# A change to a kernel

A Trainium2 kernel in raw Bass. Each change is traced through the code before it is run; then its result is given, and at the end why.

## The inputs

From the reference program:

~~~python
D_MODEL = 1024
BATCH = 1
SEQ = 512
DEPTH = 1
CHUNK = 64
Q_BLOCK = 128
MLA_HEADS = 8
MLA_NOPE = 64
MLA_ROPE = 32
MLA_QK = MLA_NOPE + MLA_ROPE
MLA_V = 64
Q_LORA = 256
KV_LORA = 128
ROPE_BASE = 10000.0
CA_HEADS = 8
CA_HEAD_DIM = 64
LEFT_CHUNKS = 8
BAND = (LEFT_CHUNKS + 1) * CHUNK
MAX_REL = 256
MLA_WIDTH = MLA_HEADS * MLA_V
CA_WIDTH = CA_HEADS * CA_HEAD_DIM
IN_WIDTHS = (Q_LORA, KV_LORA, MLA_ROPE, CA_WIDTH, CA_WIDTH, CA_WIDTH, D_MODEL, D_MODEL)
IN_WIDTH = Q_LORA + KV_LORA + MLA_ROPE + 3 * CA_WIDTH + 2 * D_MODEL
N_GROUPS = 4
EXPERTS_PER_GROUP = 8
N_EXPERTS = N_GROUPS * EXPERTS_PER_GROUP
TOP_K = 2
EXPERT_FF = 256
NORM_EPS = 1e-6
NEG_INF = -1e30
N_MOD = 6
D_MIX = 2 * D_MODEL
D_ATT = D_MIX // 2
ATT_HEAD_DIM = 64
ATT_HEADS = D_ATT // ATT_HEAD_DIM
ATT_STEPS = 128
DILATIONS = (1, 4, 16)
D_SSM = D_MIX - D_ATT
SSM_HEAD_DIM = 64
SSM_HEADS = D_SSM // SSM_HEAD_DIM
SSM_GROUPS = 2
SSM_STATE = 128
CONV_WIDTH = 4
CHUNK_2 = 128
NORM_EPS_2 = 1e-5
def setup_inputs(seed=0):
    out = dict(first_inputs(seed))
    for name, value in second_inputs(seed + 1).items():
        if name != "x":
            out[name + "_2"] = value
    return out
def setup_inputs(seed=0):
    import zlib
    import numpy as np
    out = dict(_drawn_inputs(seed))
    spreads = {}
    factors = {'g_mix': 3.245,
     'g_q': 8.0,
     'g_kv': 3.425,
     'b_re': 11.138,
     'conv_b_2': 3.549,
     'ln_b_2': 2.675,
     'b_rg': 5.2,
     'g_ffn': 2.872}
    for name, (base, spread) in spreads.items():
        noise = np.random.default_rng([zlib.crc32(name.encode()), seed]).standard_normal(out[name].shape)
        drawn = base * np.exp(spread * noise) if base else spread * noise
        out[name] = __import__('jax').numpy.asarray(drawn.astype(out[name].dtype))
    for name, factor in factors.items():
        out[name] = (out[name] * factor).astype(out[name].dtype)
    return out
~~~

## The kernel

This version passes the check below. Parts that the changes do not touch are left out, as marked.

~~~python
from contextlib import ExitStack
import numpy as np
import concourse.bass as bass
from concourse import mybir
F32 = mybir.dt.float32
F32R = mybir.dt.float32r
I32 = mybir.dt.int32
ALU = mybir.AluOpType
ACT = mybir.ActivationFunctionType
AX_X = mybir.AxisListType.X
P = 128
T = 512
TT = T // P
D = 1024
KT = D // P
RING = 8
# ... lines 17 to 20 left out
N_EXP, SLOTS = 32, 64
# ... lines 22 to 30 left out
OUT_ORDER = [(0, 0), (0, 1)] + [(i, s) for i in range(1, KT) for s in (1, 0)]
ALPHA = 2.0 ** 0.25
# ... lines 33 to 39 stand in the diff
V_NAMES = [("c", 8), ("b_ada", 48), ("g_mix", 8), ("g_ffn", 8), ("g_final", 8), ("g_q", 2), ("g_kv", 1),
           ("conv_w", 48), ("conv_b", 12), ("att_g", 8), ("ssm_g", 8), ("ln_g", 8), ("ln_b", 8),
# ... lines 42 to 53 left out
def build(nc, xT_d, vec_d, rows_d, pos_d, rel_d, wr_d, wdt_d, pre_d, moe_d, post_d, out_d):
    ctx = ExitStack()
    with ctx:
        def sb(name, shape, dt=F32):
            return ctx.enter_context(nc.sbuf_tensor(name, shape, dt))
        def sem(name):
            return ctx.enter_context(nc.semaphore(name))
# ... lines 61 to 64 left out
        ring, ring_r = region("ring", [P, PAIR_TILES, D])
        RA = sb("RA", [P, KT, T])
        RB, RBr = region("RB", [P, KT, T])
        RC, RCr = region("RC", [P, KT, T])
        RD, RDr = region("RD", [P, KT, T])
        RE, REr = region("RE", [P, KT, T])
        RF, RFr = region("RF", [P, KT, T])
        RG, RGr = region("RG", [P, KT, T])
        RH, RHr = region("RH", [P, KT, T])
        SB = sb("SB", [P, 2, T])
        PQ = sb("PQ", [P, 4, T])
        PB, SQ = PQ[:, 0:2, :], PQ[:, 2:4, :]
# ... lines 77 to 81 left out
        ones = sb("ones", [P, P])
# ... lines 83 to 85 left out
        small = sb("small", [P, 256])
# ... lines 87 to 92 left out
        ps = [ctx.enter_context(nc.psum_tensor(f"ps{i}", [P, T], F32)) for i in range(8)]
        ext_d = nc.dram_tensor("ext_scratch", [HG, 640], F32, kind="Internal").ap()
        exp_d = nc.dram_tensor("expert_rows", [ZERO_ROW + P, D], F32, kind="Internal").ap()
        mod = small[:, 8:56]
# ... lines 97 to 105 left out
        aneg = small[:, 120:136]
        tok_w = small[:, 144:152].rearrange("p (j t) -> p j t", j=2)
        tok_row = small[:, 152:160].bitcast(I32)
        slot_w = small[:, 160:162]
        strip_sum = small[:, 180:196]
# ... lines 111 to 117 stand in the diff
        def ada_mods(g, at):
            return at.rearrange("p (j b) -> p j b", b=4)
        def nmax(n, s):
            i = 140 + n % 2 * 2 + s
            return small[:, i:i + 1]
# ... lines 123 to 126 left out
            return tile[:, pair % 2 * 8:pair % 2 * 8 + 8]
        def probs(n):
# ... lines 129 to 134 stand in the diff
        cosT, sinT = PB[:, 0, :], PB[:, 1, :]
        qlT, kvT, krT = RH[:, 0:2, :], RH[:, 2, :], RH[:, 3, :]
        qnT, kvnT = RH[:, 4:6, :], RH[:, 6, :]
        qbT, kbT = RC[:, 0:4, :], RC[:, 4:8, :]
        vb, va = RF[:, 0:4, :], RF[:, 4:8, :]
# ... lines 140 to 184 left out
        w_ada = [sem(f"w_ada{n}") for n in range(3)]
# ... lines 186 to 199 left out
        w_late = [sem(f"w_late{n}") for n in range(RING - 4)]
        w_hi = sem("w_hi")
        w_split = sem("w_split")
        half_used = sem("half_used")
        ada_full = sem("ada_full")
        ada_ev = sem("ada_ev")
        ada_done = sem("ada_done")
        x_hi = sem("x_hi")
        x_lo = sem("x_lo")
        h_lo = sem("h_lo")
# ... lines 210 to 224 left out
        sq_ready = sem("sq_ready")
        sq_used = sem("sq_used")
# ... lines 227 to 229 left out
        acc = sem("acc")
        ev = [sem("ev0"), sem("ev1")]
# ... lines 232 to 268 left out
        ang_ok = sem("ang_ok")
        pos_in = sem("pos_in")
# ... lines 271 to 276 stand in the diff
        yd_full = sem("yd_full")
        yo_full = sem("yo_full")
# ... lines 279 to 301 left out
        mod_h = sem("mod_h")
# ... lines 303 to 310 left out
        def V(name, i=0, n=1):
            return vec[:, V_AT[name] + i:V_AT[name] + i + n]
        M_S1, M_G, M_O, M_Q2, M_XBC, M_Z, M_OUT = 0, 16, 40, 48, 72, 84, 100
        def home(m):
            return (m % 4) if m < M_Q2 else (m - M_Q2) % RING
        def part(m):
            return ring_r[:, RING + m % 4, :]
        def remainder(m):
            return ring_r[:, home(m), :]
        def pair_of(tile, k):
            return ring_r[:, tile:tile + 2, k * P:(k + 1) * P]
# ... lines 322 to 330 left out
        def arrival(m):
            if m < M_Q2:
                return w_in[m % 4], 16 * (m // 4 + 1), ring[:, home(m), :]
            n = m - M_Q2
            if n % RING < 4:
                return w_in[n % RING], 16 * (n // RING + 1 + M_Q2 // 4), ring[:, home(m), :]
            return w_late[n % RING - 4], 16 * (n // RING + 1), ring[:, home(m), :]
        def used(m):
            if M_V <= m < M_G:
                return acc, PE_V[(m - M_V) // 2] + 2
            if M_V2 <= m < M_XBC:
                return acc, PE_Q2 + 16 + (m - M_V2) // 2 * 2 + 2
            if M_Z <= m < M_OUT:
                return acc, z_tile(m - M_Z) + 1
            for first, e in ((M_XBC, PE_XBC), (M_Q2, PE_Q2), (M_O, PE_O)):
# ... lines 346 to 351 left out
        M_V, M_V2 = M_S1 + 12, M_Q2 + 16
# ... lines 353 to 381 left out
        def gu_done(p, n_over=0):
            return consumed(gu_at(p) + 3, n_over)
        def dn_done(p, n_over=0):
            return consumed(dn_at(p) + 1, n_over)
        def chunk_tiles(c):
            if c == 2:
                return RH[:, :, :].rearrange("p (t a) c -> p t (a c)", t=4)
            a = 8 if c == 1 else 4
            return ring[:, a:a + 4, :]
        def chunk_landed(c):
            if c in (1, 2):
                return w_ada[c], 16
            return w_ada[0], (16 if c == 0 else 32 * (c - 2))
        Z_BEHIND = 10
        PE_S1 = 0
        PE_U = PE_S1 + 14
        PE_V = (PE_S1 + 12, PE_U + 16)
        PE_OT = PE_V[1] + 2
        PE_O = PE_OT
        PE_H = PE_O + 8
        PE_Q2 = PE_H + 8
        PE_OT2 = PE_Q2 + 24
# ... lines 404 to 411 left out
        assert all(e % 2 == 0 for e in (PE_U, PE_OT, PE_O, PE_H, PE_Q2, PE_OT2, PE_XBC, PE_Z0, PE_YT, PE_ZB))
        def bank(e):
            if PE_XT <= e < PE_BT:
# ... lines 415 to 420 stand in the diff
                return PE_Z0
            return PE_ZA + i - 1 if i < Z_BEHIND else PE_ZB + i - Z_BEHIND
        def half(ap, h):
            return ap[(h % 2) * 64:(h % 2) * 64 + 64, h // 2, :]
        bias_hc = ring[:, 4:8, :].rearrange("p a (b c) -> p (a b) c", b=2)
# ... lines 426 to 441 left out
        ST_H1, ST_Q, ST_KV, ST_H2 = 0, 8, 10, 11
# ... lines 443 to 446 left out
        def _(sp):
            sp.dma_start(vec[:, :], vec_d).then_inc(c_in, 16)
            sp.dma_start(rows[:, :], rows_d.partition_broadcast(P)).then_inc(c_in, 16)
            def load_chunk(c):
# ... lines 451 to 458 stand in the diff
                    n = 17 + 3 * (2 * (c - 4) + b)
                    sp.dma_start(ring[:, 4 + 2 * b:6 + 2 * b, :],
                                 pre_d[n:n + 2].rearrange("t p d -> p t d")).then_inc(w_ada[0], 16)
            def load_tile(m):
# ... lines 463 to 476 stand in the diff
                if i % 2:
                    load_chunk(3 + i // 2)
            sp.wait_ge(ada_full, 10)
            sp.dma_start(ring[:, 4:7, :], pre_d[64:67].rearrange("t p d -> p t d")).then_inc(w_u, 16)
# ... lines 481 to 498 left out
            sp.wait_ge(acc, PE_O + 6)
            load_pair(4)
            load_pair(5)
            sp.wait_ge(acc, PE_O + KT)
            load_pair(6)
            load_pair(7)
            sp.wait_ge(ada_full, 12)
            load_pair(8)
            load_pair(9)
            sp.wait_ge(sq_used, ST_H2 + KT)
            load_pair(10)
            sp.wait_ge(acc, PE_H + 8)
# ... lines 511 to 516 left out
            with sp.Fori(0, n_over) as q:
                at = sp.value_load(units[0:1, 1, bass.ds(q, 1)], min_val=0, max_val=N_EXP - 1)
                for j in range(PAIR_LOADS):
                    if j % 2 == 0:
                        sp.wait_ge(moe_used, N_CUT + j // 2 + 1 - PASS + q * PASS)
                    sp.dma_start(moe_tile(j // 2)[:, j % 2 * D:j % 2 * D + D],
                                 moe_d[bass.ds(at * PAIR_LOADS + j, 1)].squeeze(0)).then_inc(w_moe[j // 2], 16)
# ... lines 524 to 529 left out
            for n in range(N_POST):
# ... lines 531 to 534 left out
                else:
                    sp.wait_ge(*used(M_Q2 + n - RING))
                sp.dma_start(ring[:, n % RING, :], post_d[stored_post(n)]).then_inc(arrival(M_Q2 + n)[0], 16)
            for k in range(KT):
                sp.wait_ge(fin_ok, k + 1)
                sp.dma_start(out_d[k * P:(k + 1) * P, :], RC[:, k, :]).then_inc(out_done, 16)
            sp.wait_ge(out_done, 16 * KT)
        @block.tensor
        def _(pe):
            mm = nc.tensor.matmul
            e_state = [0]
            def free_bank(e):
                assert e == e_state[0], (e, e_state[0])
                e_state[0] += 1
                if PE_Q2 + 4 <= e < PE_OT2:
                    pe.wait_ge(ev[e % 2], e // 2 - 1)
                elif PE_XT <= e < PE_BT:
                    if e >= PE_XT + 6:
                        b = e - PE_XT - 6
# ... lines 554 to 560 stand in the diff
                k_n = free or KT
                for k in range(k_n):
                    last = mm(bank(e)[:, :], w[:, k * P:(k + 1) * P], x(k), start=(k == 0), stop=(k == k_n - 1))
                last.then_inc(acc, 1)
            def split_tile(out, m, x, first=True, last=True, ready=None, n_k=KT):
                xh, xl = x
                pe.wait_ge(w_split, m + 1)
                for k in range(n_k):
                    if ready:
                        pe.wait_ge(*ready(k))
# ... lines 571 to 575 left out
            def split_column(e, m, x, ready=None):
                free_bank(e)
                split_tile(bank(e)[:, :], m, x, ready=ready).then_inc(acc, 1)
            def split_two(e, m, x, ready, between=None):
# ... lines 580 to 590 stand in the diff
                        last = mm(out, remainder(m + i)[:, w], xh(k), start=False, stop=(k == KT - 1))
                        if k == KT - 1:
                            last.then_inc(acc, 1)
                    if between:
                        between(k)
            def two(hi, lo):
                return (lambda k: hi[:, k, :]), (lambda k: lo[:, k, :])
            def split_pair_tok(e, m, x):
                xh, xl = x
                pe.wait_ge(w_split, m + 2)
                for t in range(TT):
# ... lines 602 to 610 left out
                    if t % 2:
                        last.then_inc(acc, 1)
            def stats(at, n, b, ks=None):
                for k in ks or range(n):
                    pe.wait_ge(sq_ready, at + k + 1)
                    mm(ps[b][:, :], ones[:, :], SQ[:, (at + k) % 2, :], start=(k == 0),
                       stop=(k == n - 1)).then_inc(sq_used, 1)
            def stats_summed(at, n, b):
                pe.wait_ge(sq_used, at + n - 2)
                mm(ps[b][:, :], ones[:, :], SQ[:, 1, :], start=True, stop=False).then_inc(sq_used, 1)
# ... lines 621 to 637 stand in the diff
                n = len(ADA_GROUPS[group])
                for m in range(4):
                    last = mm(ps[b][:, m * n:m * n + n], ada_rows[group][:, m * P:(m + 1) * P], strip_sum[:, 0:n],
                              start=True, stop=True)
                last.then_inc(ada_done, 1)
            def hT(k):
                return RB[:, k, :]
            def attend(groups):
# ... lines 646 to 648 left out
                def scores(n):
# ... lines 650 to 653 left out
                    if n in (2 * NPU, 2 * NPU + 1):
                        pe.wait_ge(ev[0], PE_OT2 // 2 + n % 2 - 1)
                        pe.wait_ge(ev[1], PE_OT2 // 2 + n % 2 - 1)
# ... lines 657 to 708 left out
                        spread(n // TT - 1)
                spread(last_n // TT - 1)
# ... lines 711 to 726 stand in the diff
                    stats(ST_Q, 2, 2)
# ... lines 728 to 734 stand in the diff
                    for i, (a, b) in enumerate(((0, 0), (0, 1), (1, 0))):
                        last = mm(bank(e)[:, :], w[a], x[b], start=(n == i == 0), stop=(n == len(pairs) - 1 and i == 2))
                last.then_inc(acc, 1)
# ... lines 738 to 760 left out
            for i in range(KT):
# ... lines 762 to 765 left out
                for s in range(2):
                    split_tile(ps[b + s][:, :], m + s, two(RBr, RGr)).then_inc(g_used, 1)
                pe.wait_ge(w_split, m + 3)
                for s in range(2):
                    for k in range(4 * s, 4 * s + 4):
# ... lines 771 to 776 left out
                        last = mm(out, remainder(m + 2)[:, w], REr[:, k, :], start=False, stop=(k % 4 == 3))
                last.then_inc(g_used, 1)
            pe.wait_ge(g_done, KT - 1)
            for i in range(KT):
                split_column(PE_O + i, M_O + i, two(RDr, RHr), ready=(lambda k: (g_done, k + 1)) if i == 0 else None)
# ... lines 782 to 788 stand in the diff
                pe.wait_ge(h_ok, k + 1)
# ... lines 790 to 796 left out
            for i in range(KT):
# ... lines 798 to 808 left out
                last.then_inc(acc, 1)
# ... lines 810 to 816 left out
            pe.wait_ge(ev[0], PE_Q2 // 2)
            pe.wait_ge(ev[1], PE_Q2 // 2)
# ... lines 819 to 830 left out
            def gate_up(p, at, unit, buf, gathered, q=0):
                for s in range(4):
                    pe.wait_ge(x_ev, gathered + s + 1)
                    pe.wait_ge(*moe_landed(at + s, q))
# ... lines 835 to 879 left out
            def down(p, at, q=0):
                pe.wait_ge(ht_ev, p + 1 + q)
                for f in range(2):
                    pe.wait_ge(*moe_landed(at + f, q))
# ... lines 884 to 1092 left out
            for i in range(KT):
# ... lines 1094 to 1097 left out
                for last in range(2):
# ... lines 1099 to 1104 left out
                    ready = None
                    if i == 0:
                        ready = (lambda k: (s_lo, k + 1)) if s else (lambda k: (x_lo, 16 + k + 1))
# ... lines 1108 to 1165 left out
        def _(act):
            A = nc.scalar.activation
            links = [0]
            def link(ins):
                links[0] += 1
                ins.then_inc(act_c, 1)
                act.wait_ge(act_c, links[0])
            def evict(e, what):
                pairs, scale = what
                act.wait_ge(acc, e + 1)
# ... lines 1176 to 1178 left out
            def norm(idx, at, n, b, src, ready, eps):
                for k in range(n):
                    ready(k)
                    if at + k >= 2:
                        act.wait_ge(sq_used, at + k - 1)
                    A(SQ[:, (at + k) % 2, :], src(k), ACT.Square).then_inc(sq_ready, 1)
                root(idx, at, n, b, eps)
            def square(at, k, src):
                act.wait_ge(sq_used, at + max(k - 1, 0))
                A(SQ[:, 0 if k else 1, :], src, ACT.Square).then_inc(sq_ready, 1)
            def root(idx, at, n, b, eps):
                act.wait_ge(sq_used, at + n)
# ... lines 1191 to 1194 left out
            def hi(m):
                s, count, tile = arrival(m)
                act.wait_ge(s, count)
                if m >= 4:
                    act.wait_ge(*used(m - 4))
                A(part(m), tile, ACT.Copy).then_inc(w_hi, 1)
            def attend(groups, before_last=None):
# ... lines 1202 to 1212 left out
                def evict_o(pair):
                    act.wait_ge(pv_done, TT * (pair + 1))
                    A(OT_DST[pair // PAIRS][:, pair % PAIRS, :], ps[6][:, :], ACT.Copy).then_inc(o_raw, 1)
                def evict_pt(n):
# ... lines 1217 to 1220 left out
                    A(turned_probs(n)[:, 1, 0:w], ps[5][:, 0:w], ACT.Copy).then_inc(pt_ready[1], 1)
# ... lines 1222 to 1237 left out
            act.wait_ge(c_in, 32)
            act.wait_ge(consts, 1)
# ... lines 1240 to 1246 stand in the diff
            hi(0)
# ... lines 1248 to 1261 stand in the diff
                    norm(1, ST_Q, 2, 2, lambda k: qlT[:, k, :], lambda k: None, eps1)
                if i == 9:
# ... lines 1264 to 1266 left out
            for k in range(3):
                A(RHr[:, k, :], RH[:, 4 + k, :], ACT.Copy).then_inc(u_hi, 1)
            act.wait_ge(w_u, 16)
            for j in range(2):
# ... lines 1271 to 1282 stand in the diff
            attend((0, 1))
            act.wait_ge(pt_full, 2 * NU)
            act.wait_ge(s_full, 2 * NU)
            for k in range(KT):
                act.wait_ge(o_ready, PAIRS + k + 1 if k < PAIRS else 2 * PAIRS)
                A(blocks(REr[:, k, :]), heads_out(k), ACT.Copy).then_inc(oab_hi, 1)
            for i in range(KT):
# ... lines 1290 to 1297 left out
                A(PB[:, i % 2, :], ps[b + 1][:, :], ACT.Tanh, scale=0.5).then_inc(g_tanh, 1)
# ... lines 1299 to 1310 left out
            for i in range(KT):
                e = PE_H + i
                t, feat = i // 2, slice(i % 2 * T, i % 2 * T + T)
                act.wait_ge(acc, e + 1)
                A(h2_hi[:, t, feat], bank(e)[:, :], ACT.Copy, scale=rinv_c[:, t:t + 1])
                A(h2_raw[:, t, feat], bank(e)[:, :], ACT.Copy, scale=rinv_c[:, t:t + 1]).then_inc(ev[i % 2], 1)
# ... lines 1317 to 1323 left out
            def turned_hidden(p, used_at, q=0):
# ... lines 1325 to 1327 left out
                A(hidT[:, p % 2, :, :], ps[2 + p % 2][:, 0:256].rearrange("p (f s) -> p f s", f=2),
                  ACT.Copy).then_inc(ht_ev, 1)
            def downs(p, used_at, q=0, rows=P):
# ... lines 1331 to 1333 left out
                A(Z[0:rows, p % 2, 0:T], ps[4][0:rows, :], ACT.Copy).then_inc(z_ev, 1)
                act.wait_ge(moe_used, used_at)
                A(Z[0:rows, p % 2, T:D], ps[5][0:rows, :], ACT.Copy).then_inc(z_ev, 1)
# ... lines 1337 to 1365 left out
            def weighted(t):
                act.wait_ge(g_in[t], 32)
                A(top_rows[0][:, t, :], top_rows[0][:, t, :], ACT.Copy, scale=tok_w[:, 0, t:t + 1]).then_inc(yw_ok, 1)
            def downs_split(p, used_at, q):
                u = p - last_p
                act.wait_ge(dn_half, p + 1 + q)
                A(late_z[:, u, 0, 0:T], ps[4][:, :], ACT.Copy, scale=slot_w[:, u:u + 1]).then_inc(late_hi, 1)
                act.wait_ge(moe_used, used_at)
                A(late_z[:, u, 0, T:D], ps[5][:, :], ACT.Copy, scale=slot_w[:, u:u + 1]).then_inc(late_hi, 1)
# ... lines 1375 to 1385 left out
            for k in range(KT):
                act.wait_ge(x1_ok, KT + k + 1)
                A(RBr[:, k, :], RA[:, k, :], ACT.Copy, scale=V("g_final", k)).then_inc(x_hi, 1)
                A(RC[:, k, :], RA[:, k, :], ACT.Square).then_inc(sq_ready, 1)
# ... lines 1390 to 1417 left out
            for i in range(13):
                if i < 12:
# ... lines 1420 to 1423 left out
                    if i == 10:
# ... lines 1425 to 1427 left out
                        A(tmp_t[:, :, :], tmp_t[:, :, :], ACT.Ln, bias=ones[:, 0:1]).then_inc(sp2, 1)
                    if i >= 2:
                        act.wait_ge(conv_ok, i - 1)
                    act.wait_ge(acc, PE_XBC + i + 1)
# ... lines 1432 to 1441 left out
            def gate_out(i):
# ... lines 1443 to 1445 left out
                act.wait_ge(acc, e + 1)
                A(zbuf(i), bank(e)[:, :], ACT.Silu).then_inc(ev[e % 2], 1)
            def gated(i):
# ... lines 1449 to 1451 left out
                else:
                    k = i - KT
                    square(ST_SS, k, RH[:, k, :])
                    A(RFr[:, k, :], RH[:, k, :], ACT.Copy, scale=V("ssm_g", k)).then_inc(s_hi, 1)
# ... lines 1456 to 1486 left out
            def mix_parts(dst, src, ks):
                for k in ks:
                    act.wait_ge(mixn, k + 1)
                    A(dst[:, k, :], src[:, k, :], ACT.Copy).then_inc(x_hi, 1)
# ... lines 1491 to 1505 left out
            for k in range(KT):
                act.wait_ge(cen_ok, k + 1)
                A(RB[:, k, :], RC[:, k, :], ACT.Square).then_inc(sq_ready, 1)
            act.wait_ge(d_ok, 1)
            A(SQ[:, 1, :], SQ[:, 0, :], ACT.Square).then_inc(sq_ready, 1)
            act.wait_ge(sq_used, ST_VAR + KT)
# ... lines 1512 to 1514 left out
            for k in range(KT):
                act.wait_ge(ln_ok, k + 1)
                A(RC[:, k, :], RC[:, k, :], ACT.Identity, bias=V("ln_b", k)).then_inc(fin_ok, 1)
        @block.vector
        def _(dve):
            v = nc.vector
            links = [0]
            def link(ins):
                links[0] += 1
                ins.then_inc(dve_c, 1)
                dve.wait_ge(dve_c, links[0])
            def evict(e, what):
                pairs, scale = what
                dve.wait_ge(acc, e + 1)
# ... lines 1529 to 1531 left out
            def lo(m):
                dve.wait_ge(w_hi, m + 1)
                v.tensor_tensor(remainder(m), arrival(m)[2], part(m).bitcast(F32), ALU.subtract).then_inc(w_split, 1)
            def sq_add(at, k):
# ... lines 1536 to 1542 stand in the diff
                def bias_max(n, s):
                    g, p, t = n // NPU, n % NPU // TT, T_ORDER[n % TT]
# ... lines 1545 to 1588 left out
            def angles(quarter, dst):
# ... lines 1590 to 1600 left out
                link(v.tensor_scalar(red, red, quarter * TWO_PI, 3.1415925, ALU.add, ALU.min))
                link(v.tensor_scalar(dst, red, -3.1415925, None, ALU.max))
# ... lines 1603 to 1636 stand in the diff
                    dve.wait_ge(ev[1], 2)
                    dve.wait_ge(zero_ok, 1)
                    link(v.tensor_scalar(sinT, sinT, V("sign"), None, ALU.mult))
# ... lines 1640 to 1654 left out
                if i == 10:
                    dve.wait_ge(rinv_ok, 3)
# ... lines 1657 to 1663 stand in the diff
                    v.tensor_tensor(RHr[:, 4 + k, :], RH[:, 4 + k, :], RHr[:, k, :].bitcast(F32), ALU.subtract).then_inc(u_split, 1)
                else:
                    high, low = u_parts(k - 3)
                    v.tensor_tensor(low, ring[:, 1 + k, :], high.bitcast(F32), ALU.subtract).then_inc(u_split, 1)
# ... lines 1668 to 1684 stand in the diff
                link(v.tensor_tensor(SB[:, 0, :], OTK[:, r, :], cosT, ALU.mult))
                link(v.tensor_tensor(SB[:, 1, :], PTB[:, r, :], sinT, ALU.mult))
                for h in range(4):
                    hh, o = 4 * r + h, 64 if h % 2 == 0 else 32
                    ins = v.tensor_tensor(RD[o:o + 32, hh, :], SB[32 * h:32 * h + 32, 0, :],
# ... lines 1690 to 1695 left out
            for k in range(KT):
# ... lines 1697 to 1699 left out
                v.tensor_tensor(blocks(RFr[:, k, :]), heads_out(k), blocks(REr[:, k, :].bitcast(F32)),
                                ALU.subtract).then_inc(oab_lo, 1)
            for i in range(KT):
# ... lines 1703 to 1713 left out
                v.tensor_tensor(RHr[:, i, :], SB[:, i % 2, :], RDr[:, i, :].bitcast(F32),
                                ALU.subtract).then_inc(g_done, 1)
            for i in range(KT):
# ... lines 1717 to 1721 left out
                dve.wait_ge(acc, e + 1)
                v.scalar_tensor_tensor(RA[:, i, :], bank(e)[:, :], gt1h[:, i:i + 1], RA[:, i, :], ALU.mult,
                                       ALU.add).then_inc(x1_ok, 1)
                dve.wait_ge(x1_ok, i + 1)
                dve.sem_inc(ev[e % 2], 1)
                if i == 0:
# ... lines 1728 to 1736 stand in the diff
            dve.wait_ge(lg_raw, 1)
            dve.wait_ge(rinv_ok, 4)
# ... lines 1739 to 1775 left out
            v.tensor_tensor(lane(16, 4), top2, top1, ALU.subtract).then_inc(sp1, 1)
# ... lines 1777 to 1787 left out
            for t in range(TT):
                dve.wait_ge(ev[0], PE_H // 2 + t + 1)
                dve.wait_ge(ev[1], PE_H // 2 + t + 1)
                v.tensor_tensor(h2_lo[:, t, :], h2_raw[:, t, :], h2_hi[:, t, :].bitcast(F32),
                                ALU.subtract).then_inc(h2t_ok, 1)
# ... lines 1793 to 1899 left out
            with dve.Fori(0, n_over) as q:
# ... lines 1901 to 1907 left out
                v.tensor_tensor(Xu, ps[GATHER_BANKS[0]][:, :].rearrange("p (k s) -> p k s", k=KT),
                                mod[:, 24:32].unsqueeze(2).to_broadcast([P, KT, SLOTS]), ALU.add).then_inc(x_ev, 1)
# ... lines 1910 to 1927 left out
            def late_rest(p, hf):
# ... lines 1929 to 1931 left out
                v.scalar_tensor_tensor(late_z[:, u, 1, x], ps[4 + hf][:, :], slot_w[:, u:u + 1],
                                       late_z[:, u, 0, x].bitcast(F32), ALU.mult, ALU.subtract).then_inc(z_ev, 1)
# ... lines 1934 to 1943 left out
            for k in range(KT + 1):
                if k < KT:
                    dve.wait_ge(yt_full, k + 1)
                    v.scalar_tensor_tensor(RA[:, k, :], ps[Y_BANKS[k]][:, :], mod[:, 40 + k:41 + k], RA[:, k, :], ALU.mult,
                                           ALU.add).then_inc(x1_ok, 1)
# ... lines 1949 to 1955 stand in the diff
            v.tensor_tensor(RC[:, 0:4, :], RC[:, 0:4, :], RC[:, 4:8, :], ALU.add).then_inc(sum_ok, 1)
            dve.wait_ge(sum_ok, 1)
            v.tensor_tensor(RC[:, 0:2, :], RC[:, 0:2, :], RC[:, 2:4, :], ALU.add).then_inc(sum_ok, 1)
            lo(M_Q2 + 2)
            lo(M_Q2 + 3)
            def scaled(i):
                dst, src, scale = q2_dst(i)
                dve.wait_ge(acc, PE_Q2 + i + 1)
# ... lines 1964 to 1985 left out
            for i in range(24):
# ... lines 1987 to 2005 left out
                if i >= 16:
                    k = i - 16
                    v.scalar_tensor_tensor(RA[:, k, :], RA[:, k, :], V("g_final", k), RINV[:, :], ALU.mult, ALU.mult)
            dve.wait_ge(ev[0], (PE_Q2 + 16) // 2)
            dve.wait_ge(ev[1], (PE_Q2 + 16) // 2)
# ... lines 2011 to 2017 stand in the diff
            dve.wait_ge(pv_done, 4 * NPU)
# ... lines 2019 to 2123 left out
            def state_rest(k):
                dve.wait_ge(s_hi, k + 1)
                v.scalar_tensor_tensor(RHr[:, k, :], RH[:, k, :], V("ssm_g", k), RFr[:, k, :].bitcast(F32), ALU.mult,
                                       ALU.subtract).then_inc(s_lo, 1)
# ... lines 2128 to 2132 left out
            for i in range(Z_BEHIND, 16):
                lo(M_Z + i + 2)
                if i < Z_BEHIND + 4:
                    for k in (2 * (i - Z_BEHIND), 2 * (i - Z_BEHIND) + 1):
                        v.scalar_tensor_tensor(RB[:, k, :], RB[:, k, :], V("att_g", k), RINV[:, :], ALU.mult,
                                               ALU.mult).then_inc(mixn, 1)
                if i == Z_BEHIND + 3:
                    dve.wait_ge(mixn, KT)
                    dve.sem_inc(rinv_used, 1)
# ... lines 2142 to 2148 stand in the diff
            gated(15)
            lo(M_OUT + 2)
            dve.wait_ge(rinv_ok, 7)
            def state_out(i):
                dve.wait_ge(*((acc, PE_OUT + 1) if i == 0 else (half_used, i + 1)))
# ... lines 2154 to 2158 left out
            for i in range(KT):
# ... lines 2160 to 2164 left out
                if 2 <= i < KT - 1:
# ... lines 2166 to 2168 left out
                    v.tensor_tensor(SQ[:, 1, :], first, RA[:, i - 1, :], ALU.add).then_inc(rsum_ok, 1)
# ... lines 2170 to 2175 left out
                dve.wait_ge(acc, e + 1)
                v.tensor_tensor(RA[:, i, :], RA[:, i, :], bank(e)[:, :], ALU.add).then_inc(r_ok, 1)
# ... lines 2178 to 2182 left out
            v.tensor_scalar(SQ[:, 0, :], ps[2][:, :], 1.0 / D, None, ALU.mult).then_inc(d_ok, 1)
            dve.wait_ge(d_ok, 1)
            def moved(k):
                v.tensor_tensor(RC[:, k, :], RC[:, k, :], SQ[:, 0, :], ALU.subtract).then_inc(d_ok, 1)
            moved(0)
            dve.wait_ge(sq_ready, ST_VAR + KT + 1)
            dve.wait_ge(sq_used, ST_VAR + KT - 1)
            v.scalar_tensor_tensor(SQ[:, 1, :], ps[5][:, :], 1.0 / D, SQ[:, 1, :], ALU.mult,
                                   ALU.subtract).then_inc(sq_used, 1)
# ... lines 2192 to 2201 left out
        def _(pool):
            g = nc.gpsimd
            links = [0]
            def link(ins):
                links[0] += 1
                ins.then_inc(pool_c, 1)
                pool.wait_ge(pool_c, links[0])
# ... lines 2209 to 2223 left out
            g.iota(iota64[:, :], [[1, SLOTS]], base=0, channel_multiplier=0, allow_small_or_imprecise_dtypes=True)
            pool.wait_ge(rev_in, 16)
# ... lines 2226 to 2236 stand in the diff
            link(g.memset(RD[0:32, 1:8:2, :], 0.0))
            pool.sem_inc(zero_ok, 1)
# ... lines 2239 to 2247 left out
            pool.wait_ge(sq_used, ST_H2)
            link(g.memset(SQ[:, :, :], 0.0))
            for i in range(MAX_OVER + 1):
                g.dma_start(exp_d[SURPLUS_ROW + i * P:SURPLUS_ROW + (i + 1) * P, :],
                            SQ[:, :, :].rearrange("p a b -> p (a b)")).then_inc(zero_out, 16)
# ... lines 2253 to 2326 left out
            for k in range(1, KT - 1):
                pool.wait_ge(sq_ready, ST_VAR + k + 1)
                if k > 1:
                    pool.wait_ge(sq_used, ST_VAR + k - 1)
                g.tensor_tensor(RB[:, 0, :], RB[:, 0, :], RB[:, k, :], ALU.add).then_inc(sq_used, 1)
            pool.wait_ge(d_ok, 1)
            pool.wait_ge(sq_ready, ST_VAR + KT)
            for k in range(KT - 2, KT):
                g.tensor_tensor(RC[:, k, :], RC[:, k, :], SQ[:, 0, :], ALU.subtract).then_inc(mixp, 1)
# ... lines 2336 to 2349 left out
    ada = _tiles(a["w_ada"][0])
# ... lines 2351 to 2400 left out
~~~

## The check

Each version is built for the chip and then run in the instruction-level simulator with its race detector on. The run must end, and the outputs must be finite and agree with the reference within bounds. A version can fail by a data race, a semaphore race, a deadlock, NaN or inf, wrong values, a read of memory that it has not written, or a refusal by the build. The simulator fills memory that was never written with NaN and refuses most reads of bytes that still belong to an earlier tile. The race detector takes semaphore waits and drains, with what follows from them, as order. Queue order serves between TensorE's matmuls and transposes, except in the row-tile case below; on another engine it does not order a compute instruction's write after an earlier compute instruction's read, whatever the distance. It also counts as data races, when nothing orders them, two engines on one PSUM bank and 32-partition quadrant, reads included; two matmuls from different row tiles of one tiling mode into one bank and quadrant; and two Pool instructions in which different Q7 cores both read or both write the same 16 partitions, the cores being counted from each operand's start partition. A wait on an engine's compute instruction covers its earlier compute instructions. Most reads of SBUF or PSUM bytes last written under another tensor's name are refused, padding included.

## Change 1, to the kernel above

~~~diff
--- before.py
+++ after.py
@@ -33,7 +33,8 @@
 SSM_H, SSM_P = 16, 64
 N_PRE = 16 + 48 + 3 + 24 + 8
 N_ADA = 48
-ADA_GROUPS = (range(0, 4), range(4, 10), range(10, 12))
+ADA_GROUPS = (range(2, 4), range(0, 2), range(4, 10), range(10, 12))
+ADA_FIRST = (2, 3, 0, 1)
 ADA_WIDE = max(len(g) for g in ADA_GROUPS)
 PAIR_TILES = 12
 N_POST = 8 * 3 + 12 + 8 + 8 + 16
@@ -111,7 +112,7 @@
         half_sum = small[:, 196:232]
         rinv_c = small[:, 232:236]
         late_w = small[:, 164:180].rearrange("p (t e) -> p t e", t=TT)
-        ada_rows = [RF[:, 4, :], RF[:, 5, :], RC[:, 4, :]]
+        ada_rows = [RF[:, 4, :], RF[:, 5, :], RF[:, 4, :], RC[:, 4, :]]
         def ada_cols(g, at):
             n = len(ADA_GROUPS[g])
             return at[:, 0:4 * n].rearrange("p (b j) -> p j b", j=n)
@@ -129,6 +130,11 @@
             return (SB, PB)[n % 2]
         def turned_probs(n):
             return (PTB, OTK)[n % 2]
+        shift_parts = RFr[:, 6, 0:2 * KT].rearrange("p (k s) -> p k s", s=2)
+        shift_rows = RF[0:2, 7, 0:2 * P]
+        shift_cols = small[:, 236:238]
+        def h1_square(k):
+            return SQ[:, 1, :] if k == 0 else (PB, SQ)[k % 2][:, 0, :]
         def zbuf(i):
             return (SB, PB)[i % 4 // 2][:, i % 2, :]
         ext_row = PTB[0:HG, :, :].rearrange("p a b -> p (a b)")[:, 0:640]
@@ -271,6 +277,7 @@
         zero_ok = sem("zero_ok")
         ext_ok = sem("ext_ok")
         h2t_ok = sem("h2t_ok")
+        shift_full = sem("shift_full")
         sp1 = sem("sp1")
         sp2 = sem("sp2")
         xg_ok = sem("xg_ok")
@@ -415,6 +422,8 @@
                 return ps[e - PE_XT]
             if PE_YT <= e < PE_ZB:
                 return ps[YT_BANKS[e - PE_YT]]
+            if e < PE_S1 + 2:
+                return ps[e - PE_S1]
             return ps[(e - PE_Q2) % 4] if PE_Q2 <= e < PE_OT2 else ps[6 + e % 2]
         def z_tile(i):
             if i == 0:
@@ -451,8 +460,9 @@
                 if c < 4:
                     if c == 3:
                         sp.wait_ge(ada_full, 1)
+                    at = 4 * ADA_FIRST[c]
                     sp.dma_start(chunk_tiles(c),
-                                 pre_d[4 * c:4 * c + 4].rearrange("t p d -> p t d")).then_inc(w_ada[c % 3], 16)
+                                 pre_d[at:at + 4].rearrange("t p d -> p t d")).then_inc(w_ada[c % 3], 16)
                     return
                 sp.wait_ge(ada_full, c)
                 for b in range(2):
@@ -463,14 +473,17 @@
                 if m >= 4:
                     sp.wait_ge(*used(m - 4))
                 sp.dma_start(ring[:, home(m), :], pre_d[stored(m)]).then_inc(w_in[m % 4], 16)
-            load_chunk(0)
             for a in (0, 4):
                 sp.dma_start(RA[:, a:a + 4, :],
                              xT_d[a * P:(a + 4) * P, :].rearrange("(k p) t -> p k t", p=P)).then_inc(x_in, 16)
-            for c in range(1, 4):
-                load_chunk(c)
-            for m in range(4):
-                load_tile(m)
+            load_chunk(0)
+            load_chunk(1)
+            load_tile(0)
+            load_tile(1)
+            load_chunk(2)
+            load_chunk(3)
+            load_tile(2)
+            load_tile(3)
             load_chunk(4)
             for i in range(4, 14):
                 load_tile(i)
@@ -554,7 +567,7 @@
                         pe.wait_ge(ev[b], (PE_XT + 1 - b) // 2)
                 elif PE_YT <= e < PE_ZB:
                     pe.wait_ge(ev[e % 2], PE_YT // 2 + (e >= PE_YT + 6))
-                elif e >= 2 and not PE_Q2 + 2 <= e < PE_OT2:
+                elif e >= 4 and not PE_Q2 + 2 <= e < PE_OT2:
                     pe.wait_ge(ev[e % 2], e // 2)
             def column(e, w, x, free=None):
                 free_bank(e)
@@ -580,11 +593,12 @@
                 xh, xl = x
                 free_bank(e)
                 free_bank(e + 1)
-                pe.wait_ge(w_split, m + 2)
                 for k in range(KT):
                     pe.wait_ge(*ready(k))
                     w = slice(k * P, (k + 1) * P)
                     for i in range(2):
+                        if k == 0:
+                            pe.wait_ge(w_split, m + i + 1)
                         out = bank(e + i)[:, :]
                         mm(out, part(m + i)[:, w], xh(k), start=(k == 0), stop=False)
                         mm(out, part(m + i)[:, w], xl(k), start=False, stop=False)
@@ -621,17 +635,18 @@
                 pe.wait_ge(sq_ready, at + n)
                 mm(ps[b][:, :], ones[:, :], SQ[:, 0, :], start=False, stop=True).then_inc(sq_used, 1)
             def ada_chunk(c):
-                group = [g for g in range(3) if c in ADA_GROUPS[g]][0]
-                j = c - ADA_GROUPS[group][0]
+                n = ADA_FIRST[c] if c < 4 else c
+                group = [g for g in range(4) if n in ADA_GROUPS[g]][0]
+                j = n - ADA_GROUPS[group][0]
                 pe.wait_ge(*chunk_landed(c))
-                if c == 10:
-                    pe.wait_ge(ada_ev, 1)
+                if c in (4, 10):
+                    pe.wait_ge(ada_ev, group - 1)
                 mine = slice(ADA_WIDE - 1 - j, ADA_WIDE - 1 - j + 32)
                 for k in range(KT):
                     g = k % 4
                     last = mm(ps[3 + group % 2][32 * g:32 * g + 32, :], cpad[:, k, mine],
                               chunk_tiles(c)[:, :, k * P:(k + 1) * P], start=(j == 0 and k < 4),
-                              stop=(c == ADA_GROUPS[group][-1] and k >= 4))
+                              stop=(n == ADA_GROUPS[group][-1] and k >= 4))
                 last.then_inc(ada_full, 1)
             def ada_turn(group, b):
                 pe.wait_ge(ada_ev, group + 1)
@@ -711,16 +726,33 @@
             pe.wait_ge(consts, 1)
             pe.wait_ge(cact_ok, 1)
             ada_chunk(0)
+            stats_summed(ST_H1, KT, 2)
             ada_chunk(1)
-            stats_summed(ST_H1, KT, 2)
-            ada_chunk(2)
-            ada_chunk(3)
-            ada_turn(0, 0)
+            ada_turn(0, 5)
             h = two(RBr, RGr)
-            split_two(PE_S1, M_S1, h, lambda k: (h_lo, k + 1))
-            ada_chunk(4)
+            def shift_chunks(k):
+                if k in (3, 5):
+                    ada_chunk(2 + k // 5)
+                if k == 6:
+                    ada_turn(1, 5)
+            def shift_products():
+                pe.wait_ge(mod_h, KT + 1)
+                for k in range(KT):
+                    mm(ps[5][0:2, P:3 * P], shift_parts[:, k, :], pair_of(RING, k), start=(k == 0), stop=False)
+                    last = mm(ps[5][0:2, P:3 * P], shift_parts[:, k, :], pair_of(0, k), start=False, stop=(k == KT - 1))
+                last.then_inc(shift_full, 1)
+            def shift_turn():
+                pe.wait_ge(mod_h, KT + 2)
+                for i in range(2):
+                    last = mm(ps[5][:, i:i + 1], shift_rows[:, i * P:(i + 1) * P], ones[0:2, 0:1], start=True, stop=True)
+                last.then_inc(shift_full, 1)
+            split_two(PE_S1, M_S1, h, lambda k: (h_lo, k + 1), shift_chunks)
+            shift_products()
             for i in range(2, 12):
-                split_column(PE_S1 + i, M_S1 + i, h)
+                split_column(PE_S1 + i, M_S1 + i, h, ready=(lambda k: (h_lo, KT + k + 1)) if i == 2 else None)
+                if i == 2:
+                    shift_turn()
+                    ada_chunk(4)
                 if i % 2:
                     ada_chunk(4 + i // 2)
                 if i == 7:
@@ -728,7 +760,7 @@
                 if i == 9:
                     stats(ST_KV, 1, 2)
             split_pair_tok(PE_V[0], M_V, h)
-            ada_turn(1, 1)
+            ada_turn(2, 5)
             def up(e, pairs):
                 free_bank(e)
                 for n, (w, x) in enumerate(pairs):
@@ -782,7 +814,7 @@
                 if i in (2, 6):
                     ada_chunk(10 + i // 6)
                 if i == 7:
-                    ada_turn(2, 5)
+                    ada_turn(3, 5)
             stats_summed(ST_H2, KT, 2)
             pe.wait_ge(w_small, 32)
             for k in range(KT):
@@ -1240,7 +1272,9 @@
             A(cpad[:, :, ADA_WIDE - 1], V("c", 0, 8), ACT.Silu).then_inc(cact_ok, 1)
             act.wait_ge(x_in, 32)
             for k in range(KT):
-                square(ST_H1, k, RA[:, k, :])
+                if k >= 3:
+                    act.wait_ge(sq_used, k - 2)
+                A(h1_square(k), RA[:, k, :], ACT.Square).then_inc(sq_ready, 1)
             root(0, ST_H1, KT, 2, eps1)
             act.wait_ge(ext_ok, 1)
             act.dma_start(ext_d, ext_row[:, :]).then_inc(ext_out, 16)
@@ -1248,14 +1282,24 @@
             hi(1)
             for k in range(KT):
                 act.wait_ge(mod_h, k + 1)
+                A(RBr[:, k, :], RD[:, k, :], ACT.Copy).then_inc(x_hi, 1)
+                if k in (4, 6):
+                    hi(k // 2)
+            act.wait_ge(mod_h, KT + 1)
+            act.wait_ge(acc, PE_S1 + 2)
+            for k in range(KT):
                 A(RBr[:, k, :], RD[:, k, :], ACT.Identity, bias=mod[:, k:k + 1]).then_inc(x_hi, 1)
             for i in range(12):
-                hi(i + 2)
+                if i >= 2:
+                    hi(i + 2)
                 if i == 6:
                     act.wait_ge(ang_ok, 2)
                     A(sinT, sinT, ACT.Sin)
                     A(cosT, cosT, ACT.Sin).then_inc(rope_ok, 1)
-                if i % 2:
+                if i == 1:
+                    act.wait_ge(mod_h, KT + 3)
+                    A(qlT[:, 1, :], bank(PE_S1 + 1)[:, :], ACT.Identity, bias=shift_cols[:, 1:2]).then_inc(ev[1], 1)
+                elif i % 2:
                     evict(PE_S1 + i, s1_dst(i))
                 if i == 7:
                     act.wait_ge(ev[0], 1)
@@ -1271,12 +1315,12 @@
                 A(u_parts(j)[0], ring[:, 4 + j, :], ACT.Copy).then_inc(u_hi, 1)
             evict(PE_V[0] + 1, v_dst(PE_V[0] + 1, 1))
             A(u_parts(2)[0], ring[:, 6, :], ACT.Copy).then_inc(u_hi, 1)
-            hi(M_V + 2)
-            hi(M_V + 3)
             act.wait_ge(ext_out, 16)
             for c in range(16):
                 if c % 2:
                     evict(PE_U + c, u_dst(c))
+                if c in (3, 5):
+                    hi(M_V + 2 + c // 4)
             act.dma_start(bias_hc, bass.AP(ext_d.tensor, 0, [[1, P], [640, HG], [1, T]])).then_inc(bias_in, 16)
             evict(PE_V[1] + 1, v_dst(PE_V[1] + 1, 3))
             act.wait_ge(lat_ok, 1)
@@ -1536,7 +1580,7 @@
                 dve.wait_ge(sq_ready, at + k + 1)
                 v.tensor_tensor(SQ[:, 1, :], SQ[:, 1, :], SQ[:, 0, :], ALU.add).then_inc(sq_used, 1)
             def ada_out(group):
-                dve.wait_ge(ada_full, ADA_GROUPS[group][-1] + 1)
+                dve.wait_ge(ada_full, (2, 4, 10, 12)[group])
                 v.tensor_copy(ada_rows[group], ps[3 + group % 2][:, :]).then_inc(ada_ev, 1)
             def attend(groups, before_last=None):
                 first, last_n = groups[0] * NPU, (groups[-1] + 1) * NPU
@@ -1603,34 +1647,55 @@
                 dve.sem_inc(ang_ok, 1)
             dve.wait_ge(c_in, 32)
             for k in range(1, KT - 1):
-                sq_add(ST_H1, k)
+                dve.wait_ge(sq_ready, k + 1)
+                v.tensor_tensor(SQ[:, 1, :], SQ[:, 1, :], h1_square(k), ALU.add).then_inc(sq_used, 1)
             ada_out(0)
-            lo(0)
             dve.wait_ge(ada_done, 1)
-            link(v.tensor_tensor(ada_mods(0, mod[:, 0:16]), ada_cols(0, ps[0]), ada_mods(0, V("b_ada", 0, 16)), ALU.add))
+            link(v.tensor_tensor(ada_mods(0, mod[:, 8:16]), ada_cols(0, ps[5]), ada_mods(0, V("b_ada", 8, 8)), ALU.add))
             link(v.scalar_tensor_tensor(A1, mod[:, 8:16], 1.0, V("g_mix", 0, 8), ALU.add, ALU.mult))
             dve.wait_ge(rinv_ok, 1)
+            def scaled_rest(k):
+                dve.wait_ge(x_hi, k + 1)
+                v.tensor_tensor(RGr[:, k, :], RD[:, k, :], RBr[:, k, :].bitcast(F32), ALU.subtract).then_inc(h_lo, 1)
             def h_rest(k):
-                dve.wait_ge(x_hi, k + 1)
+                dve.wait_ge(x_hi, KT + k + 1)
                 v.scalar_tensor_tensor(RGr[:, k, :], RD[:, k, :], mod[:, k:k + 1], RBr[:, k, :].bitcast(F32),
                                        ALU.add, ALU.subtract).then_inc(h_lo, 1)
             for k in range(KT):
                 v.scalar_tensor_tensor(RD[:, k, :], RA[:, k, :], A1[:, k:k + 1], RINV[:, :], ALU.mult,
                                        ALU.mult).then_inc(mod_h, 1)
                 if k:
-                    h_rest(k - 1)
-            h_rest(KT - 1)
+                    scaled_rest(k - 1)
+            scaled_rest(KT - 1)
             dve.sem_inc(rinv_used, 1)
             dve.wait_ge(w_split, 2)
+            lo(2)
+            lo(3)
+            ada_out(1)
+            dve.wait_ge(ada_done, 2)
+            link(v.tensor_tensor(ada_mods(1, mod[:, 0:8]), ada_cols(1, ps[5]), ada_mods(1, V("b_ada", 0, 8)), ALU.add))
+            link(v.tensor_copy(shift_parts[:, :, 0], mod[:, 0:8]))
+            v.tensor_tensor(shift_parts[:, :, 1], mod[:, 0:8], shift_parts[:, :, 0].bitcast(F32), ALU.subtract).then_inc(mod_h, 1)
+            for k in range(KT):
+                h_rest(k)
+                if k == 3:
+                    dve.wait_ge(shift_full, 1)
+                    v.tensor_copy(shift_rows, ps[5][0:2, P:3 * P]).then_inc(mod_h, 1)
             for i in range(12):
-                lo(i + 2)
+                if i >= 2:
+                    lo(i + 2)
                 if i == 1:
                     dve.wait_ge(w_small, 32)
                     v.tensor_copy(w_r[:, :, 0:36], w_r_in)
                     v.tensor_copy(wdt[:, :, :], wdt_in)
                 if i in (4, 5):
                     angles(0.25 * (i - 4), (sinT, cosT)[i - 4])
-                if i % 2 == 0:
+                if i == 0:
+                    dve.wait_ge(shift_full, 2)
+                    v.tensor_copy(shift_cols, ps[5][:, 0:2]).then_inc(mod_h, 1)
+                    dve.wait_ge(mod_h, KT + 3)
+                    v.tensor_scalar(qlT[:, 0, :], bank(PE_S1)[:, :], shift_cols[:, 0:1], None, ALU.add).then_inc(ev[0], 1)
+                elif i % 2 == 0:
                     evict(PE_S1 + i, s1_dst(i))
                 if i == 7:
                     dve.wait_ge(rope_ok, 1)
@@ -1657,7 +1722,7 @@
                     v.scalar_tensor_tensor(kvnT, kvT, V("g_kv"), RINV[:, :], ALU.mult, ALU.mult).then_inc(lat_n, 1)
                     dve.wait_ge(lat_n, 3)
                     dve.sem_inc(rinv_used, 1)
-            ada_out(1)
+            ada_out(2)
             def u_lo(k):
                 dve.wait_ge(u_hi, k + 1)
                 if k < 3:
@@ -1668,17 +1733,18 @@
             for k in range(5):
                 u_lo(k)
             evict(PE_V[0], v_dst(PE_V[0], 0))
-            u_lo(5)
-            lo(M_V + 2)
-            lo(M_V + 3)
-            dve.wait_ge(ada_done, 2)
-            v.tensor_tensor(ada_mods(1, mod[:, 16:40]), ada_cols(1, ps[1]), ada_mods(1, V("b_ada", 16, 24)),
+            dve.wait_ge(ada_done, 3)
+            v.tensor_tensor(ada_mods(2, mod[:, 16:40]), ada_cols(2, ps[5]), ada_mods(2, V("b_ada", 16, 24)),
                             ALU.add).then_inc(mod_ok, 2)
             dve.wait_ge(mod_ok, 2)
             link(v.scalar_tensor_tensor(A2, mod[:, 32:40], 1.0, V("g_ffn", 0, 8), ALU.add, ALU.mult))
             link(v.tensor_scalar(gt1h, mod[:, 16:24], 0.5, None, ALU.mult))
             for c in range(0, 16, 2):
                 evict(PE_U + c, u_dst(c))
+                if c == 2:
+                    u_lo(5)
+                if c in (4, 6):
+                    lo(M_V + 2 + c // 6)
             for r in range(2):
                 dve.wait_ge(ev[0], (PE_U + 4 + 2 * r) // 2 + 1)
                 dve.wait_ge(ev[1], (PE_U + 5 + 2 * r) // 2 + 1)
@@ -1728,9 +1794,9 @@
                     dve.wait_ge(g_used, 24)
                 v.tensor_scalar(RB[:, i, :], RA[:, i, :], A2[:, i:i + 1], None, ALU.mult).then_inc(h_ok, 1)
                 if i == 6:
-                    ada_out(2)
-            dve.wait_ge(ada_done, 3)
-            link(v.tensor_tensor(ada_mods(2, mod[:, 40:48]), ada_cols(2, ps[5]), ada_mods(2, V("b_ada", 40, 8)), ALU.add))
+                    ada_out(3)
+            dve.wait_ge(ada_done, 4)
+            link(v.tensor_tensor(ada_mods(3, mod[:, 40:48]), ada_cols(3, ps[5]), ada_mods(3, V("b_ada", 40, 8)), ALU.add))
             def lane(a, n):
                 return SB[:, 0, a:a + n]
             L = OTK[:, 1, 0:144].rearrange("p (t n) -> p t n", t=TT)
@@ -1949,7 +2015,7 @@
                 if k == 0:
                     lo(M_Q2 + 1)
                 if k:
-                    dve.wait_ge(x_hi, KT + k)
+                    dve.wait_ge(x_hi, 2 * KT + k)
                     v.scalar_tensor_tensor(RFr[:, k - 1, :], RA[:, k - 1, :], V("g_final", k - 1),
                                            RBr[:, k - 1, :].bitcast(F32), ALU.mult, ALU.subtract).then_inc(x_lo, 1)
             dve.wait_ge(sq_ready, ST_F + KT)
@@ -2011,7 +2077,7 @@
             dve.sem_inc(rinv_used, 1)
             def x_rest(ks):
                 for k in ks:
-                    dve.wait_ge(x_hi, 16 + k + 1)
+                    dve.wait_ge(x_hi, 24 + k + 1)
                     v.tensor_tensor(RDr[:, k, :], RA[:, k, :], RCr[:, k, :].bitcast(F32), ALU.subtract).then_inc(x_lo, 1)
             attend((2, 3), lambda: x_rest(range(3)))
             x_rest(range(3, KT))
@@ -2142,7 +2208,7 @@
                 gated(i - 2)
                 if Z_BEHIND < i <= Z_BEHIND + 4:
                     for k in (2 * (i - Z_BEHIND - 1), 2 * (i - Z_BEHIND - 1) + 1):
-                        dve.wait_ge(x_hi, 24 + k + 1)
+                        dve.wait_ge(x_hi, 32 + k + 1)
                         v.tensor_tensor(REr[:, k, :], RB[:, k, :], RGr[:, k, :].bitcast(F32),
                                         ALU.subtract).then_inc(x_lo, 1)
             gated(14)
@@ -2226,11 +2292,10 @@
             g.tensor_copy(ext_row[:, 0:255], ext_row[:, 255:256].to_broadcast([HG, 255])).then_inc(ext_ok, 1)
             link(g.memset(MASK[:, :], 0.0))
             g.memset(MASK[0:64, 448:512], NEG)
-            pool.wait_ge(w_hi, 2)
-            pool.wait_ge(w_split, 1)
-            g.tensor_tensor(remainder(1), arrival(1)[2], part(1).bitcast(F32), ALU.subtract).then_inc(w_split, 1)
-            pool.wait_ge(w_split, 2)
-            pool.wait_ge(h_lo, KT)
+            for m in range(2):
+                pool.wait_ge(w_hi, m + 1)
+                g.tensor_tensor(remainder(m), arrival(m)[2], part(m).bitcast(F32), ALU.subtract).then_inc(w_split, 1)
+            pool.wait_ge(h_lo, 2 * KT)
             g.memset(RE[96:128, 0:8:2, :], 0.0)
             g.memset(RE[0:32, 1:8:2, :], 0.0)
             g.memset(RD[96:128, 0:8:2, :], 0.0)
~~~

### Trace

1. The hunks in order.
- Constants and views: four ada groups, load order `ADA_FIRST`, a fourth `ada_rows`, and new `shift_parts` (RF row 6), `shift_rows` (RF row 7), `shift_cols` (`small` 236:238) and `h1_square`.
- `shift_full`; `bank` sends the first two S1 columns to ps0 and ps1; the `free_bank` threshold rises from 2 to 4.
- SP: x loads first, chunk offset `4 * ADA_FIRST[c]`, tiles 0 and 1 ahead of chunks 2 and 3.
- PE: `split_two` waits tile by tile; `ada_chunk` and `ada_turn` are regrouped; `stats_summed` moves ahead of `ada_chunk(1)`; shift products and turns are added in ps5.
- ACT: squares into PB/SQ, a scaled copy of h, a second biased copy, `hi(2)` and `hi(3)` moved early.
- DVE: `scaled_rest`, the shift split, a second `h_rest`, altered first evictions, `u_lo` and `lo` moved.
- Later `x_hi` offsets grow by 8. Pool takes remainders 0 and 1 and waits `h_lo` for 16.

2. Group arithmetic. Position c=0 has n=2, group 0, j=0; c=1 has n=3, j=1 and stop; c=2 has n=0, group 1; c=3 has n=1 and stop. SP loads tiles 8..11 for c=0, matching n=2. Group 0 therefore holds mods 8..15 and group 1 holds 0..7, and DVE writes `mod[:, 8:16]` and then `mod[:, 0:8]`. Banks are ps3, ps4, ps3, ps4. `if c in (4, 10): pe.wait_ge(ada_ev, group - 1)` gives 1 and 2, the evictions of groups 0 and 1. Both reuses close.

3. Square buffers. k=0 goes to SQ1, k=1 to SQ0, k=2 to PB0, k=3 to SQ0 after `sq_used` 1, and k=7 to SQ0 after 5. The add of k=5 is the fifth `sq_used`, so SQ0 is free at k=7. `stats_summed` waits 6, so SQ1 holds the sum over k=0..6 and SQ0 holds k=7. Its two matmuls bring `sq_used` to 8, which `root` waits for. The numbers close.

4. What did the old position of `stats_summed` order? Old PE order: `ada_chunk(0)`, `ada_chunk(1)`, `stats_summed`. New order: `ada_chunk(0)`, `stats_summed(ST_H1, KT, 2)`, `ada_chunk(1)`. In `chunk_tiles`, `a = 8 if c == 1 else 4`, so chunk 1 occupies `ring[:, 8:12, :]`. Also `def part(m): return ring_r[:, RING + m % 4, :]` with RING = 8, so part(0) is tile 8 and part(1) is tile 9 of the same region. Those bytes serve both as chunk 1's matmul operand and as the destination of `hi(0)` and `hi(1)`.

5. Does another wait keep ACT's `hi(0)` behind `ada_chunk(1)`? The ACT lines run without a gap: squares, `root(0, ST_H1, KT, 2, eps1)`, `act.wait_ge(ext_ok, 1)`, the `ext_d` DMA, `hi(0)`, `hi(1)`.
- `root` waits `sq_used` 8. Formerly that covered `ada_chunk(1)`, because the Trainium skill says matmuls start and complete in program order. Now chunk 1's matmuls come after that increment, so it covers only `ada_chunk(0)`. Four lines of `root` are left out; as a routine shared by several norms it takes no chunk argument.
- `ext_ok` comes from Pool's work on `ext_row` and shows no PE dependence.
- `hi(0)` itself waits `arrival(0)`, namely `w_in[0]` >= 16. SP issues `load_chunk(0)`, `load_chunk(1)`, `load_tile(0)`, `load_tile(1)` with no `ada_full` wait among them. `load_tile` waits only for m >= 4, and so does `hi`.
Nothing orders the write of `part(0)` after PE's reads of `ring[:, 8, ...]`. The same holds for tile 9 and `hi(1)`. `hi(2)` and `hi(3)` are safe: they follow `mod_h` 5 and 7, which follow `ada_done` 1 and hence both chunks of group 0.

6. Would timing hide it? PE starts chunk 1's eight 512-column matmuls once `w_ada[1]` reaches 16, and tile 0 follows chunk 1 on the same queue. ACT is ready after `root`. The accesses fall close together, and a race is judged by order in any case.

7. Shift products. They read `pair_of(RING, k)` and `pair_of(0, k)`, tiles 8, 9, 0 and 1, after `mod_h` 9, hence after `split_two` has issued its two `acc` increments. `hi(4)` comes at i=2, after ACT's i=1 wait for `mod_h` 11, which follows `shift_full` 2, so tile 8 is safe there. SP's `load_tile(4)` writes `ring[:, 0, :]` after `load_chunk(4)` (`ada_full` 4, reached within `split_two`) and `used(0)`. The deciding return of `used` for S1 tiles is left out. The new semaphore `shift_full` is not awaited by SP in any printed line, so if that return is the tile's own `acc` count, this is a second race, on remainders 0 and 1.

8. PSUM ps5. `ada_turn(0, 5)` writes columns 0:8; DVE reads them before `ada_out(1)`, whose `ada_ev` 2 releases `ada_turn(1, 5)`. Shift products wait `mod_h` 9, after DVE's second read. `shift_turn` waits `mod_h` 10, raised by the copy of ps5[0:2]. Order closes at every step.

9. Progress. PE's `ada_chunk(2)` needs `w_ada[2]`, with no circular wait. `ada_chunk(3)` needs chunk 3, whose load waits `ada_full` 1. DVE's `lo(2)` waits `w_hi` 3, given by `hi(2)` after `mod_h` 5, before DVE blocks. The second RBr write waits `acc` 2, after all reads of the scaled h. PE's i=2 column waits `h_lo` 9..16; DVE's h_rest pauses at k=3 only for `shift_full` 1, which PE has already issued. No cycle appears.

10. Counts. `x_hi` rises by 8 before later users, so KT+k becomes 2*KT+k, 16 becomes 24 and 24 becomes 32. Consistent.

11. Weighing. The fault of step 5 exists on every schedule: ACT writes ring tiles 8 and 9 with no order against PE's chunk 1 reads, and it sits near the kernel's start. Step 7's SP load is a possible later one of the same class. Stale or overwritten weights would also spoil values, but the detector should speak first. The forecast is a data race.

Verdict before the run: it fails with a data race (chance of passing: 5 in 100).

### Result

The version failed with a data race.

~~~text
RaceCondition: Single-core race (core 0)
READ(PQ) without proper synchronization with prior op WRITE(PQ) which is DVE instruction #1, but this READ is only synchronized with DVE instructions through #0.
Prior Instruction I-9393 : DVE TensorTensor wait:S[sq_ready]>=2 out=[dt.float32@PQ_set+1536:[[2048, 128], [1, 512]]] in=[dt.float32@PQ_set+1536:[[2048, 128], [1, 512]], dt.float32@PQ_set+1024:[[2048, 128], [1, 512]]] op=AluOpType.add  update:S[sq_used]++1
Current Instruction I-9395 : DVE TensorTensor wait:S[sq_ready]>=3 out=[dt.float32@PQ_set+1536:[[2048, 128], [1, 512]]] in=[dt.float32@PQ_set+1536:[[2048, 128], [1, 512]], dt.float32@PQ_set:[[2048, 128], [1, 512]]] op=AluOpType.add  update:S[sq_used]++1
~~~

## Trying a fix

The DVE add for k=2 (`sq_ready` >= 3) reads SQ row 1, at PQ+1536, which the k=1 add wrote; only DVE #0 is covered. The former `square` waited `sq_used` >= k-1, so its `sq_ready` carried the previous add. `h1_square` lets k=2 go unheld and later squares wait only k-2, so every add from k=2 lacks its predecessor. Each add must wait `sq_used` >= k-1; this keeps the extra square buffer.

Two more missing orders need cure. By step 5, `hi(0)` and `hi(1)` overwrite chunk 1's tiles, so ACT needs `ada_full` 2. By step 7, `load_tile(4)` and `load_tile(5)` likely wait only the first columns' `acc`, while `shift_products` still reads tiles 0 and 1, so SP needs `shift_full` 1.

~~~diff
--- before.py
+++ after.py
@@ -486,4 +486,5 @@
             load_tile(3)
             load_chunk(4)
+            sp.wait_ge(shift_full, 1)
             for i in range(4, 14):
                 load_tile(i)
@@ -1279,4 +1280,5 @@
             act.wait_ge(ext_ok, 1)
             act.dma_start(ext_d, ext_row[:, :]).then_inc(ext_out, 16)
+            act.wait_ge(ada_full, 2)
             hi(0)
             hi(1)
@@ -1649,4 +1651,5 @@
             for k in range(1, KT - 1):
                 dve.wait_ge(sq_ready, k + 1)
+                dve.wait_ge(sq_used, k - 1)
                 v.tensor_tensor(SQ[:, 1, :], SQ[:, 1, :], h1_square(k), ALU.add).then_inc(sq_used, 1)
             ada_out(0)
~~~

The sum now follows its own last write at every k, and `sq_used` still counts six adds and two matmuls. Chunk 1 needs nothing from `hi(0)`, and the shift products need only tiles and chunks loaded before SP's new wait, so neither wait closes a cycle. Later increments of both semaphores follow the counted ones. The remaining risk is another race or progress fault in left-out lines, such as the moved `u_lo(5)` or the reuse of PB. Chance of passing: 77 in 100.

The patched version passed the check.

The pass confirms the add order: the reported race is gone and no other shows. No run tested the waits for `ada_full` 2 or `shift_full` 1 alone, and the second rests partly on the left-out return of `used`; the patched version was not run on a chip. The patch cures the fault and keeps the extra square buffer. It holds `hi(0)` until chunk 1's matmuls are done, and SP's loads from `load_tile(4)` on until the shift products are done.

## Why change 1 failed

The deciding rule, from the Trainium skill's Vector engine page, is that queue order does not make a same-engine read-after-write safe. Before the change, ACT's back-pressure wait in `square` put each add behind the one before it, although DVE itself waited only `sq_ready`. The page measured stale reads of scalars and of a tile's tail. Here each read starts 512 columns behind the write, so harm on a chip is unclear.

The trace in hindsight. The verdict was right, but by another cause: step 5's ACT write against chunk 1, where the run reported two DVE adds. Step 3 decided it and is false: "The numbers close". It checked the reuse of the square buffers but not the running sum.

Step 11's "the detector should speak first" came true, for another pair. Step 5's race follows from the printed lines, apart from `root` and Pool's lines before `ext_ok`, both partly left out. Step 7's doubt rests on the left-out return of `used`. The patched version has a wait against each, but no run shows either fault.

Step 7's "hence" is also wrong, though its conclusion holds. `mod_h` 9 follows `ada_turn(1, 5)`, at k=6 inside `split_two`, and does not wait for `acc`. PE's program order puts the shift products after both `acc` increments.

Step 9's "which PE has already issued" is not ensured: nothing orders the shift products before DVE reaches its wait at k=3. The wait still ends, since `mod_h` 9, the last thing that the products need from DVE, comes before `h_rest`.

To carry over. When a producer's waits are relaxed by giving it more buffers, recheck each consumer that accumulates in place: the old back-pressure wait may have been the only order between its consecutive read-modify-writes.
